# A change to a kernel

A Trainium2 kernel in raw Bass. Each change is traced through the code before it is run; then its result is given, and at the end why.

## The inputs

From the reference program:

~~~python
D_MODEL = 1024
BATCH = 1
SEQ = 1024
DEPTH = 1
DEC_BATCH = 1
DEC_SEQ = 256
PAST_LEN = 128
D_MIX = D_MODEL
HEAD_DIM = 64
D_ATTN = D_MIX // 2
N_HEADS = D_ATTN // HEAD_DIM
N_KV_HEADS = 2
Q_PER_KV = N_HEADS // N_KV_HEADS
D_KV = N_KV_HEADS * HEAD_DIM
D_CONV = D_MIX - D_ATTN
CONV_WIDTH = 31
CONV_PAD = CONV_WIDTH // 2
D_IN = D_ATTN + 2 * D_KV + 2 * D_CONV
N_EXPERTS = 16
CAPACITY_FACTOR = 2
D_EXPERT = D_MODEL
GRID_W = 64
ROPE_THETA = 10000.0
ROPE_AXIS_DIM = HEAD_DIM // 2
Q_BLOCK = 128
EPS = 1e-6
kernel_name = "hybrid_conformer_axialgqa_ec_moe_encoder"
_drawn_inputs = setup_inputs
def setup_inputs(seed: int = 0) -> dict:
    key = jax.random.key(seed)
    ks = jax.random.split(key, 24)
    f32 = jnp.float32
    nrm = lambda k, shape, sc: jax.random.normal(k, shape, f32) * sc
    D = D_MODEL
    return {
        "x_prompt": nrm(ks[0], (BATCH, SEQ, D), 1.0),
        "x_sample": nrm(ks[1], (DEC_BATCH, DEC_SEQ, D), 1.0),
        "c_prompt": nrm(ks[2], (BATCH, D), 1.0),
        "c_sample": nrm(ks[3], (DEC_BATCH, D), 1.0),
        "ada_w": nrm(ks[4], (DEPTH, D, 6 * D), 0.5 * D ** -0.5),
        "ada_b": nrm(ks[5], (DEPTH, 6 * D), 0.02),
        "norm_mix": 1.0 + nrm(ks[6], (DEPTH, D), 0.05),
        "w_in": nrm(ks[7], (DEPTH, D, D_IN), D ** -0.5),
        "q_norm": 1.0 + nrm(ks[8], (DEPTH, HEAD_DIM), 0.05),
        "k_norm": 1.0 + nrm(ks[9], (DEPTH, HEAD_DIM), 0.05),
        "conv_w": nrm(ks[10], (DEPTH, CONV_WIDTH, 1, D_CONV), CONV_WIDTH ** -0.5),
        "conv_b": nrm(ks[11], (DEPTH, D_CONV), 0.02),
        "conv_ln_g": 1.0 + nrm(ks[12], (DEPTH, D_CONV), 0.05),
        "conv_ln_b": nrm(ks[13], (DEPTH, D_CONV), 0.02),
        "w_out": nrm(ks[14], (DEPTH, D_MIX, D), D_MIX ** -0.5),
        "norm_ffn": 1.0 + nrm(ks[15], (DEPTH, D), 0.05),
        "w_router": nrm(ks[16], (DEPTH, D, N_EXPERTS), D ** -0.5),
        "w_gate": nrm(ks[17], (DEPTH, N_EXPERTS, D, D_EXPERT), D ** -0.5),
        "w_up": nrm(ks[18], (DEPTH, N_EXPERTS, D, D_EXPERT), D ** -0.5),
        "w_down": nrm(ks[19], (DEPTH, N_EXPERTS, D_EXPERT, D), D_EXPERT ** -0.5),
    }
def setup_inputs(seed=0):
    import zlib
    import numpy as np
    out = dict(_drawn_inputs(seed))
    spreads = {}
    factors = {'ada_b': 3.94,
     'norm_mix': 6.786,
     'q_norm': 8.0,
     'k_norm': 8.0,
     'conv_b': 8.0,
     'conv_ln_g': 7.046,
     'conv_ln_b': 8.0,
     'norm_ffn': 5.212}
    for name, (base, spread) in spreads.items():
        noise = np.random.default_rng([zlib.crc32(name.encode()), seed]).standard_normal(out[name].shape)
        drawn = base * np.exp(spread * noise) if base else spread * noise
        out[name] = __import__('jax').numpy.asarray(drawn.astype(out[name].dtype))
    for name, factor in factors.items():
        out[name] = (out[name] * factor).astype(out[name].dtype)
    return out
~~~

## The kernel

This version passes the check below. Parts that the changes do not touch are left out, as marked.

~~~python
from contextlib import ExitStack
import numpy as np
import concourse.bass as bass
from concourse import mybir
F32 = mybir.dt.float32
F32R = mybir.dt.float32r
U32 = mybir.dt.uint32
ACT = mybir.ActivationFunctionType
ALU = mybir.AluOpType
AX = mybir.AxisListType
P = 128
D = 1024
KC = D // P
SP_TOK, SS_TOK = 1024, 256
TOK = SP_TOK + SS_TOK
NT = TOK // P
NPAIR = NT // 2
HD = 64
NH = 8
NKV = 2
QPK = NH // NKV
DA = NH * HD
DKV = NKV * HD
DC = D - DA
CC = DC // P
TAPS = 31
# ... lines 27 to 36 left out
A_SAMPLE = PAD + SP_TOK + 2 * PAD
# ... lines 38 to 48 stand in the diff
ADA_SETS = ((SHIFT1, 4), (GATE1, 4), (SCALE2, 4))
ROW_C, ROW_NMIX, ROW_NFFN, ROW_CB, ROW_LG, ROW_LB, ROW_AB = 0, 16, 24, 32, 36, 40, 44
ROWS = ROW_AB + 48
def encoder_layer(nc, x_p, x_s, c_p, c_s, ada_w, ada_b, norm_mix, w_in, q_norm, k_norm, conv_w, conv_b,
# ... lines 53 to 57 left out
    small = base
    Z1 = small + 16384
    Z2 = Z1 + 81920
    Z3 = Z2 + 93184
    at = {"small": small}
    def put(name, shape, dt, offset):
        return nc.alloc_sbuf_tensor_at(name, shape, dt, offset=offset)
    def keep(name, shape, dt=F32):
# ... lines 66 to 70 left out
    ident = keep("ident", [P, P])
    ones = keep("ones", [P, P])
# ... lines 73 to 75 left out
    mod = keep("mod", [P, 6 * KC, 2])
    a1 = keep("a1", [P, KC, 2])
    a2 = keep("a2", [P, KC, 2])
    ss_x = keep("ss_x", [P, 2])
# ... lines 80 to 86 left out
    eps_col = keep("eps_col", [P, 1])
# ... lines 88 to 95 left out
    mod_rows = keep("mod_rows", [P, ADA_BLOCK])
    rope_c = put("rope_c", [P, 8, 2, HD], F32, at["small"])
    rope_s = put("rope_s", [P, 8, 2, HD], F32, at["small"] + 4096)
    gate1_row = put("gate1_row", [P, 2, D], F32, at["small"])
    assert at["small"] + 8192 <= Z1, at["small"] + 8192 - Z1
    x_in = put("x_in", [P, 2, D], F32, Z1)
    h_t = put("h_t", [P, 2, KC, 2 * P], F32, Z1 + 8192)
    w_in_sb = put("w_in_sb", [P, KC, D_IN], F32, Z1 + 24576)
    ada = [put(f"ada{k}", [P, 4 * ADA_BLOCK], F32, Z2 + 8192 * k if k < KC - 1 else Z1 + 8192) for k in range(KC)]
    rows = put("rows", [ROWS, P], F32, Z3)
# ... lines 106 to 128 stand in the diff
    mix_t = put("mix_t", [P, CC, TOK], F32, Z1 + 57344)
# ... lines 130 to 138 stand in the diff
    h2_t = put("h2_t", [P, KC, 2 * P], F32, Z2 + 65536)
    w_hi = put("w_hi", [P, KC, D], F32R, Z2)
# ... lines 141 to 147 stand in the diff
    LOW2 = 32
    RANKED = LOW2 + NE
    aff_h = put("aff_h", [P, HT, 3, NE], F32, Z2 + 87040)
# ... lines 151 to 163 left out
    STREAM = NPH * KC
    RING = STREAM // 2
# ... lines 166 to 174 left out
    x_lo = put("x_lo", [P, KC, P], F32R, Z3 + 12288)
    gate2_p = put("gate2_p", [P, D], F32, Z3 + 16384)
    hid = put("hid", [CAP_P, D], F32, Z2 + 65536)
# ... lines 178 to 190 stand in the diff
            return two[k // 2][:, k % 2, :]
        def sem(name):
            return ctx.enter_context(nc.semaphore(name))
# ... lines 194 to 200 left out
        x_loaded = sem("x_loaded")
# ... lines 202 to 211 left out
        mod_ready = sem("mod_ready")
# ... lines 213 to 215 left out
        x_squared = sem("x_squared")
# ... lines 217 to 231 left out
        rot1_ready = sem("rot1_ready")
# ... lines 233 to 239 stand in the diff
        q_copied = sem("q_copied")
# ... lines 241 to 251 left out
        centred = sem("centred")
        squared = sem("squared")
        var_ready = sem("var_ready")
        root_ready = sem("root_ready")
        inv_ready = sem("inv_ready")
        scaled = sem("scaled")
        conv_out = sem("conv_out")
# ... lines 259 to 264 left out
        mix_gated = sem("mix_gated")
# ... lines 266 to 307 left out
        chunk_used = sem("chunk_used")
# ... lines 309 to 318 left out
        y_p_ready = sem("y_p_ready")
# ... lines 320 to 326 stand in the diff
        pe_steps = sem("pe_steps")
# ... lines 328 to 341 left out
        order(("q", NPAIR - 1, 0), 3)
# ... lines 343 to 348 stand in the diff
        def a_cols(p):
            return A_SAMPLE if group(p) else A_PROMPT + 2 * P * p
# ... lines 351 to 365 left out
        def last_tile(i, l, first):
            j, t0, _, s0 = phases[i]
            if first:
# ... lines 369 to 379 stand in the diff
            for r, src, n in ((ROW_C, c_p[0], KC), (ROW_C + KC, c_s[0], KC), (ROW_NMIX, norm_mix[0], KC),
                              (ROW_NFFN, norm_ffn[0], KC), (ROW_CB, conv_b[0], CC), (ROW_LG, ln_g[0], CC),
                              (ROW_LB, ln_b[0], CC), (ROW_AB, ada_b[0], 6 * KC)):
                sp.dma_start(rows[r:r + n, :], src.rearrange("(k q) -> k q", q=P)).then_inc(rows_loaded, 16)
            sp.dma_start(taps_row[:, :], conv_w[0, :, 0, :]).then_inc(rows_loaded, 16)
# ... lines 385 to 387 left out
                return slice(P * c, P * c + ADA_BLOCK * n)
# ... lines 389 to 395 stand in the diff
                    sp.dma_start(sin_sb[:, :, :], rope_sin.rearrange("(t q) i -> q t i", q=P)).then_inc(gains_loaded, 16)
# ... lines 397 to 407 stand in the diff
            for k in range(KC):
                if k == 2:
                    sp.wait_ge(qkv_ready, 2 * NT)
                sp.dma_start(ada2[k][:, :], ada_view[k, :, ada_cols(1)]).then_inc(ada_loaded[k // 2], 16)
            for k in range(KC):
                if k < KC - 1:
                    sp.wait_ge(ada_used, (KC - 1) + k + 1)
                else:
# ... lines 416 to 422 stand in the diff
            down_view = w_down[0].rearrange("e (k q) n -> e q k n", q=P)
            def load_gate_up(e, h, before=None):
                for i in range(KC // 2):
                    if before is not None:
                        sp.wait_ge(chunk_used, before + KC * h + 2 * i + 2)
                    pair = slice(2 * i, 2 * i + 2)
                    sp.dma_start(raw[h][:, pair, 0:D // 2], gate_view[e, h, :, pair, :]).then_inc(raw_loaded[2 * h + i // 2], 16)
                    sp.dma_start(raw[h][:, pair, D // 2:D], up_view[e, h, :, pair, :]).then_inc(raw_loaded[2 * h + i // 2], 16)
            def load_down(e, before=None):
                for i in range(KC // 2):
                    if before is not None:
                        sp.wait_ge(chunk_used, before + 2 * KC + 2 * i + 2)
                    pair = slice(2 * i, 2 * i + 2)
# ... lines 436 to 462 left out
        def _(pool):
# ... lines 464 to 484 left out
            for q in range(NT):
# ... lines 486 to 489 left out
                pool.tensor_tensor(sq[:, :, :], qk[a][:, :, :], qk[a][:, :, :], ALU.mult).then_inc(sq_ready, 1)
# ... lines 491 to 497 stand in the diff
                        last = pool.tensor_tensor(out[:, h0:h0 + nh, :, b], even[:, h0:h0 + nh, :, 1 - b], t, ALU.mult)
# ... lines 499 to 506 left out
            j0, t0, _, _ = phases[0]
# ... lines 508 to 521 left out
            for span in range(len(SPANS)):
                pool.wait_ge(conv_done[span], CC * TAPS)
            pool.memset(aff_h[:, :, 1, :], 0.0).then_inc(padding_made, 1)
            for q in range(NT):
                p, a = q // 2, q % 2
# ... lines 527 to 537 stand in the diff
                pool.wait_ge(idx_copied, n)
                pool.sem_inc(pool_steps, 1)
# ... lines 540 to 571 left out
        def _(act):
# ... lines 573 to 576 left out
            def copy_rows(s):
                r = STRIP * ADA_SETS[s][1]
# ... lines 579 to 584 stand in the diff
                act.wait_ge(x_loaded, 16 * (p + 1))
# ... lines 586 to 594 stand in the diff
                n = turn_at["x", p] + i
                act.wait_ge(t_ready[n % 2], n // 2 + 1)
# ... lines 597 to 607 stand in the diff
                    src = bank(n % 2)[0:HD, :].rearrange("d (h q) -> d h q", h=4)
                    last = act.activation(q_st[0:HD, t, 4 * i:4 * i + 4, :], src, ACT.Copy)
# ... lines 610 to 614 left out
            def copies(p, a):
# ... lines 616 to 619 left out
                act.wait_ge(qkv_ready, 2 * q + 1)
# ... lines 621 to 627 stand in the diff
            def sigmoid(p, i):
# ... lines 629 to 663 left out
            def squares(s):
                for c in range(CC):
# ... lines 666 to 674 stand in the diff
                    act.activation(c_t[s][:, c, :], c_t[s][:, c, :], ACT.Silu, scale=cols[:, ROW_LG + c:ROW_LG + c + 1],
                                   bias=cols[:, ROW_LB + c:ROW_LB + c + 1]).then_inc(conv_out, 1)
# ... lines 677 to 688 stand in the diff
                act.activation(probs[:, h % 2, 0:P * nk], two[h % 2][:, :, :].rearrange("p b n -> p (b n)")[:, 0:P * nk], ACT.Exp,
                               bias=negmax[:, h:h + 1]).then_inc(probs_ready, 1)
# ... lines 691 to 702 left out
            def high_weights(k):
                act.wait_ge(w_out_loaded, 16)
                act.wait_ge(q_copied, SP_TOK // P * NKV * QPK)
                act.activation(w_hi[:, k, :], w_out_sb[:, k, :], ACT.Copy).then_inc(w_hi_ready, 1)
            def tile_high(q):
# ... lines 708 to 714 stand in the diff
            exponent(0, 0, phases[0][2])
            for i, (j, t0, nt, s0) in enumerate(phases):
                def soft(l, first, last):
                    n = (l + s0) * QPK
                    nxt_nk = nt if not last else phases[i + 1][2] if i + 1 < len(phases) else None
                    for h in range(QPK):
# ... lines 721 to 725 left out
                        if h == 2 and not (first and i == 0):
                            mix_out(*last_tile(i, l, first))
                if t0 == 0:
# ... lines 729 to 740 stand in the diff
                            high_weights(k)
                    if j == 1:
# ... lines 743 to 753 stand in the diff
# ... lines 754 to 789 left out
# ... lines 790 to 798 stand in the diff
            def split_high(e, c):
                ph, k = c // KC, c % KC
                act.wait_ge(raw_loaded[c // 4], (32 if ph == 2 else 64) * (e + 1))
                act.wait_ge(chunk_used, STREAM * e + c + 1)
                act.activation(high[c % RING][:, :], raw[ph][:, k, :], ACT.Copy).then_inc(hi_ready, 1)
# ... lines 804 to 815 left out
            def strips_x(e):
                act.wait_ge(xs_turned, e + 1)
                for k in range(KC):
                    last = act.activation(xs_t[:, k, :], bank(7)[:, CAP_S * k:CAP_S * (k + 1)], ACT.Identity,
                                          scale=a2[:, k, 1:2], bias=mod[:, SHIFT2 + k, 1:2])
# ... lines 821 to 824 left out
            act.wait_ge(mix_ready, NT)
            for c in range(5):
                split_high(0, c)
            for a in range(2):
                act.wait_ge(xn_stored[a], 16 * NPAIR)
# ... lines 830 to 835 stand in the diff
# ... lines 836 to 870 left out
        def _(pe):
# ... lines 872 to 878 left out
            def mod_step(s, k, w, loaded):
                if s == 0 and k == 0:
                    pe.wait_ge(silu_ready, 1)
                if s and k == 0:
                    pe.wait_ge(rows_copied, s)
                pe.wait_ge(ada_loaded[k // 2], 32 * loaded)
                for j in range(ADA_SETS[s][1]):
                    last = pe.matmul(bank(2)[STRIP * j:STRIP * (j + 1), :], silu_pad[:, k, :], w[:, ADA_BLOCK * j:ADA_BLOCK * (j + 1)],
                                     start=(k == 0), stop=(k == KC - 1))
                last.then_inc(rows_ready if k == KC - 1 else ada_used, 1)
# ... lines 889 to 975 left out
            pe.wait_ge(qkv_copied, 2 * NT)
# ... lines 977 to 1000 stand in the diff
                mod_step(2, k, ada2[k], 3)
            pe.wait_ge(mod_ready, 2)
# ... lines 1003 to 1013 stand in the diff
# ... lines 1014 to 1051 left out
            for i, (j, t0, nt, s0) in enumerate(phases):
# ... lines 1053 to 1070 left out
                    steps_of(pe, nt, attend)
# ... lines 1072 to 1087 stand in the diff
                    pe.wait_ge(mix_gated, q - 1)
                attn, conv = tile_parts(mix_lo, c_lo, q)
# ... lines 1090 to 1142 left out
            for i in range(HT):
                last = pe.transpose(bank(4)[0:RANKED, P * i:P * (i + 1)], aff_h[:, i, :, :].rearrange("p h e -> p (h e)"), ident[:, :])
            last.then_inc(aff_turned, 1)
# ... lines 1146 to 1159 stand in the diff
            turn_logits(NPAIR - 1, NPAIR)
            pe.wait_ge(aff_ready, 2)
            for t in range(SP_TOK // P, NT):
# ... lines 1163 to 1168 stand in the diff
            for i in range(2):
# ... lines 1170 to 1175 left out
            def chunk(e, c, s_hi_k, s_lo_k, b):
# ... lines 1177 to 1179 left out
                for h in range(2):
                    half = slice(512 * h, 512 * h + 512)
# ... lines 1182 to 1234 left out
            def expert(e, more):
# ... lines 1236 to 1270 left out
                for k in range(4, KC):
# ... lines 1272 to 1278 stand in the diff
            strips(0, 0)
# ... lines 1280 to 1283 left out
        def _(dve):
# ... lines 1285 to 1312 left out
            def mod_cols(s, turned=7):
                c0, nb = ADA_SETS[s]
                for j in range(nb):
                    c = c0 + 4 * j
                    bias = cols[:, ROW_AB + c:ROW_AB + c + 4].unsqueeze(2).to_broadcast([P, 4, 2])
# ... lines 1318 to 1322 left out
            def scale_of(out, norm_row, scale_col):
                gain = cols[:, norm_row:norm_row + KC].unsqueeze(2).to_broadcast([P, KC, 2])
                dve.scalar_tensor_tensor(out=out[:, :, :], in0=mod[:, scale_col:scale_col + KC, :], scalar=1.0, in1=gain,
                                         op0=ALU.add, op1=ALU.mult).then_inc(scale_ready, 1)
# ... lines 1327 to 1333 stand in the diff
                    k = 2 * i + c
                    last = dve.tensor_scalar(h_t[:, (p + 1) % 2, k, :], bank(n % 2)[:, 256 * c:256 * (c + 1)], a1[:, k, g:g + 1],
# ... lines 1336 to 1344 stand in the diff
                                             q_st[0:HD, t, 4 * i:4 * i + 4, :].bitcast(F32), ALU.subtract)
# ... lines 1346 to 1351 left out
            def qk_norm(q):
# ... lines 1353 to 1356 left out
                dve.reciprocal(rs_q[:, a, :], rt_q[:, a, :]).then_inc(q_recip, 1)
                dve.wait_ge(q_recip, q + 1)
                dve.tensor_tensor(qk[a][:, :, :], qk[a][:, :, :], rs_q[:, a, :].unsqueeze(2).to_broadcast([P, 10, HD]),
# ... lines 1360 to 1366 stand in the diff
                dve.tensor_tensor(qk[a][:, :, :], rot1[:, :, :], rot2[:, :, :], ALU.add).then_inc(rotated, 1)
# ... lines 1368 to 1374 stand in the diff
                if isinstance(k, int) and k == 0:
                    dve.tensor_scalar(c_t[s][:, c, :], a_t[:, c, o:o + n], taps[:, c, 0:1], cols[:, ROW_CB + c:ROW_CB + c + 1],
                                      ALU.mult, ALU.add).then_inc(conv_done[s], 1)
                else:
                    dve.wait_ge(conv_done[s], k * CC + (c + 1 - CC))
                    dve.scalar_tensor_tensor(out=c_t[s][:, c, :], in0=a_t[:, c, bass.ds(k + o, n)], scalar=taps[:, c, bass.ds(k, 1)],
                                             in1=c_t[s][:, c, :], op0=ALU.mult, op1=ALU.add).then_inc(conv_done[s], 1)
            def some_taps(s, first, last):
# ... lines 1383 to 1399 stand in the diff
                if p:
# ... lines 1401 to 1427 left out
                    low_out(NPAIR - 1, a, i)
# ... lines 1429 to 1464 stand in the diff
            scale_of(a2, ROW_NFFN, SCALE2)
# ... lines 1466 to 1478 left out
            def divide(step):
                dve.wait_ge(weighed, step * QPK + 2 * QPK)
                o = bank(6)[:, 0:QPK * (HD + 1)].rearrange("q (h d) -> q h d", h=QPK)
                dve.reciprocal(rsum[:, :, :], o[:, :, HD:HD + 1]).then_inc(sums_inverted, 1)
                dve.wait_ge(sums_inverted, step + 1)
# ... lines 1484 to 1510 stand in the diff
                    step_taps(0)
# ... lines 1512 to 1520 left out
                elif j == 0:
# ... lines 1522 to 1532 stand in the diff
                    low_weights(7)
# ... lines 1534 to 1551 left out
            def h2_out(p):
# ... lines 1553 to 1555 left out
                for i in range(1, 4, 2):
                    n = 4 * p + i
                    dve.wait_ge(t2_ready[n % 2], n // 2 + 1)
                    for c in range(2):
                        k = 2 * i + c
# ... lines 1561 to 1567 stand in the diff
            gate_mix(0)
# ... lines 1569 to 1745 left out
    row = (pos // 64).astype(np.float32)
# ... lines 1747 to 1760 left out
        args.append(nc.dram_tensor(name, a.shape, mybir.dt.from_np(a.dtype), kind="ExternalInput").ap())
    for name, shape in (("out_prompt", (1, SP_TOK, D)), ("out_sample", (1, SS_TOK, D))):
        args.append(nc.dram_tensor(name, shape, F32, kind="ExternalOutput").ap())
# ... lines 1764 to 1766 left out
~~~

## The check

Each version is built for the chip and then run in the instruction-level simulator with its race detector on. The run must end, and the outputs must be finite and agree with the reference within bounds. A version can fail by a data race, a semaphore race, a deadlock, NaN or inf, wrong values, a read of memory that it has not written, or a refusal by the build. The simulator fills memory that was never written with NaN and refuses most reads of bytes that still belong to an earlier tile.

## Change 1, to the kernel above

~~~diff
--- before.py
+++ after.py
@@ -38,11 +38,9 @@
 A_LEN = A_SAMPLE + SS_TOK + PAD
 A_ROW = A_LEN + 4
 C_SAMPLE = SP_TOK + 2 * PAD
-SPANS = ((0, SP_TOK // 2), (SP_TOK // 2, SP_TOK // 2), (C_SAMPLE, SS_TOK))
-SPAN = SP_TOK // 2
+FIRST = 3 * P
+SPANS = ((C_SAMPLE, SS_TOK), (0, FIRST), (FIRST, SP_TOK - FIRST))
 PROMPT_TILES = SP_TOK // P
-STEP_TAPS = 2
-assert STEP_TAPS * 2 * PROMPT_TILES >= TAPS
 SHIFT1, SCALE1, GATE1, SHIFT2, SCALE2, GATE2 = (i * KC for i in range(6))
 ADA_BLOCK = 512
 STRIP = 32
@@ -106,23 +104,23 @@
     taps_row = put("taps_row", [TAPS, DC], F32, Z3 + 512)
     gains = put("gains", [P, 2, HD], F32, Z3 + 2560)
     ngains = put("ngains", [P, 2, HD], F32, Z3 + 3072)
-    cos_sb = put("cos_sb", [P, 8, HD // 2], F32, Z1 + 16384)
-    sin_sb = put("sin_sb", [P, 8, HD // 2], F32, Z1 + 17408)
+    cos_sb = put("cos_sb", [P, 8, HD // 2], F32, Z3 + 4096)
+    sin_sb = put("sin_sb", [P, 8, HD // 2], F32, Z3 + 5120)
     q_st = put("q_st", [P, NT, NH, P], F32R, Z2)
     k_hi = put("k_hi", [P, NKV, TOK], F32R, Z2 + 40960)
     k_lo = put("k_lo", [P, NKV, TOK], F32R, Z2 + 51200)
     v_one = put("v_one", [P, NT, NKV, HD + 1], F32, Z2 + 61440)
     a_t = put("a_t", [P, CC, A_ROW], F32, Z2 + 71680)
-    junk = put("junk", [P, D], F32, Z3 + 4096)
-    qk = [put(f"qk{i}", [P, 10, HD], F32, Z3 + 8192 + 2560 * i) for i in range(2)]
-    sq = put("sq", [P, 10, HD], F32, Z3 + 13312)
+    junk = put("junk", [P, 2, 2, D], F32, Z1 + 8192)
+    qk = [put(f"qk{i}", [P, 10, HD], F32, Z3 + 10240 + 2560 * i) for i in range(2)]
+    sq = put("sq", [P, 10, HD], F32, Z3 + 15360)
     rot1 = sq
-    rot2 = put("rot2", [P, 10, HD], F32, Z3 + 15872)
-    sig = put("sig", [P, 2, 2 * P], F32, Z3 + 18432)
+    rot2 = put("rot2", [P, 10, HD], F32, Z3 + 17920)
+    sig = put("sig", [P, 2, 2 * P], F32, Z2 + 4096 * (SP_TOK // P - 2))
     ada2_at = [Z1, Z1 + 8192] + [Z1 + 32768 + 8192 * i for i in range(KC - 2)]
     ada2 = [put(f"ada2_{k}", [P, 4 * ADA_BLOCK], F32, ada2_at[k]) for k in range(KC)]
-    diag = [put(f"diag{i}", [P, 2, 4, P], F32, o) for i, o in enumerate((Z1 + 28672, Z3 + 16384))]
-    c_t = [put(f"c_t{i}", [P, CC, n], F32, Z3 + 8192 * i) for i, (_, n) in enumerate(SPANS)]
+    c_at = (Z3, Z3 + 4096, Z3 + 10240)
+    c_t = [put(f"c_t{i}", [P, CC, n], F32, c_at[i]) for i, (_, n) in enumerate(SPANS)]
     w_out_sb = put("w_out_sb", [P, KC, D], F32, Z1)
     probs = put("probs", [P, 2, SP_TOK], F32, Z1 + 32768)
     probs_t = put("probs_t", [P, KC, QPK, P], F32, Z1 + 40960)
@@ -130,9 +128,9 @@
     q_now = put("q_now", [P, 2, P], F32R, Z1 + 77824)
     out_rows = put("out_rows", [P, QPK, HD], F32, Z1 + 78848)
     rsum = put("rsum", [P, QPK, 1], F32, Z1 + 79872)
-    sq_c = [put(f"sq_c{i}", [P, CC, SPANS[i][1]], F32, o) for i, o in enumerate((Z1 + 16384, Z1 + 45056, Z2 + 88064))]
-    rt_c = [put(f"rt_c{i}", [P, SPANS[i][1]], F32, o) for i, o in enumerate((Z1 + 24576, Z1 + 53248, Z2 + 92160))]
-    rs_c = [put(f"rs_c{i}", [P, SPAN], F32, o) for i, o in enumerate((Z1 + 26624, Z1 + 55296))]
+    sq_c = [put(f"sq_c{i}", [P, CC, SPANS[i][1]], F32, o) for i, o in enumerate((Z1 + 16384, Z1 + 20480, Z1 + 45056))]
+    rt_c = [put(f"rt_c{i}", [P, SPANS[i][1]], F32, o) for i, o in enumerate((Z1 + 26624, Z1 + 27648, Z2 + 88064))]
+    rs_c = [put(f"rs_c{i}", [P, SPANS[i][1]], F32, o) for i, o in enumerate((Z1 + 29184, Z1 + 30208, Z2 + 90624))]
     x_again = put("x_again", [P, 2, D], F32, Z1 + 32768)
     x1 = put("x1", [P, 2, D], F32, Z1 + 40960)
     xn2 = put("xn2", [P, 2, D], F32, Z1 + 49152)
@@ -141,7 +139,7 @@
     w_lo = put("w_lo", [P, KC, D], F32R, Z1)
     s_hi = put("s_hi", [P, 2, KC, P], F32R, Z2 + 73728)
     mix_lo = put("mix_lo", [P, CC, TOK], F32R, Z1 + 57344)
-    c_lo = [put(f"c_lo{i}", [P, CC, n], F32R, Z3 + 8192 * i) for i, (_, n) in enumerate(SPANS)]
+    c_lo = [put(f"c_lo{i}", [P, CC, n], F32R, c_at[i]) for i, (_, n) in enumerate(SPANS)]
     logits_t = put("logits_t", [NE, TOK], F32, Z2 + 81920)
     HALF = SP_TOK // 2
     HT = HALF // P
@@ -178,13 +176,14 @@
     hid_hi = put("hid_hi", [P, KC, P], F32R, Z2 + 69632)
     hid_lo = put("hid_lo", [P, KC, P], F32R, Z2 + 73728)
     ye_p = put("ye_p", [CAP_P, D], F32, Z2 + 77824)
-    diag2 = put("diag2", [P, 2 * KC, P], F32, Z2 + 73728)
     xs_t = put("xs_t", [P, KC, CAP_S], F32, Z2 + 81920)
     hs_t = put("hs_t", [P, KC, CAP_S], F32, Z2 + 82944)
     hid_s = put("hid_s", [2 * CAP_S, 2, D // 4], F32, Z2 + 83968)
     ye_s = put("ye_s", [P, D // 4], F32, Z2 + 86016)
     sil_s = put("sil_s", [P, 2, D // 4], F32, Z2 + 88064)
     gate2_s = put("gate2_s", [P, D // 4], F32, at["small"])
+    bias_rows = put("bias_rows", [8, D // 4], F32, at["small"] + 8192)
+    assert at["small"] + 8192 + D <= Z1
     with ExitStack() as ctx:
         two = [ctx.enter_context(nc.psum_tensor(f"banks{2 * i}", [P, 2, 512], F32)) for i in range(4)]
         def bank(k):
@@ -233,7 +232,7 @@
         rot2_ready = sem("rot2_ready")
         rotated = sem("rotated")
         high_ready = sem("high_ready")
-        diag_ready = sem("diag_ready")
+        bias_rows_loaded = sem("bias_rows_loaded")
         gate_rows_ready = sem("gate_rows_ready")
         gate_rows_copied = sem("gate_rows_copied")
         conv_done = [sem(f"conv_done{s}") for s in range(len(SPANS))]
@@ -320,7 +319,6 @@
         y_s_ready = sem("y_s_ready")
         scattered = sem("scattered")
         ye_free = sem("ye_free")
-        diag2_made = sem("diag2_made")
         gate2_made = sem("gate2_made")
         gate2_ready = sem("gate2_ready")
         strip_no_made = sem("strip_no_made")
@@ -343,6 +341,10 @@
         order(("q", NPAIR - 1, 1), 3)
         def group(p):
             return 1 if p == NPAIR - 1 else 0
+        def pair(p):
+            return (p + NPAIR - 1) % NPAIR
+        def tile(q):
+            return 2 * pair(q // 2) + q % 2
         def x_rows(p):
             src = x_s[0] if group(p) else x_p[0, 2 * P * p:2 * P * (p + 1), :]
             return src.rearrange("(a q) d -> q a d", q=P)
@@ -369,11 +371,11 @@
                 pj, pt0, pnt, _ = phases[i - 1]
                 return s0 - 1, pt0 + pnt - 1, pj
             return l + (s0 - 1), l + (t0 - 1), j
-        MEAN_BANK = (0, 1, 3)
-        VAR_BANK = (1, 1, 3)
+        STAT_BANK = (((3, 0, SS_TOK),), ((6, 0, FIRST),), ((1, 0, 512), (3, 512, SP_TOK - FIRST)))
         def tile_parts(t_mix, t_c, q):
-            o = P * (q % (SPAN // P))
-            return t_mix[:, :, P * q:P * (q + 1)], t_c[q // (SPAN // P)][:, :, o:o + P]
+            s = 0 if q >= PROMPT_TILES else 1 if q < FIRST // P else 2
+            o = P * (q - (PROMPT_TILES, 0, FIRST // P)[s])
+            return t_mix[:, :, P * q:P * (q + 1)], t_c[s][:, :, o:o + P]
         block = ctx.enter_context(nc.Block())
         @block.sync
         def _(sp):
@@ -389,7 +391,7 @@
             for k in range(KC):
                 sp.dma_start(ada[k][:, :], ada_view[k, :, ada_cols(0)]).then_inc(ada_loaded[k // 2], 16)
                 if k == 3:
-                    sp.dma_start(x_in[:, :, :], x_rows(0)).then_inc(x_loaded, 16)
+                    sp.dma_start(x_in[:, :, :], x_rows(pair(0))).then_inc(x_loaded, 16)
                     sp.dma_start(gains[:, 0, :], q_norm[0].partition_broadcast(P)).then_inc(gains_loaded, 16)
                     sp.dma_start(gains[:, 1, :], k_norm[0].partition_broadcast(P)).then_inc(gains_loaded, 16)
                     sp.dma_start(cos_sb[:, :, :], rope_cos.rearrange("(t q) i -> q t i", q=P)).then_inc(gains_loaded, 16)
@@ -397,11 +399,13 @@
             w_view = w_in[0].rearrange("(k q) n -> q k n", q=P)
             sp.dma_start(w_in_sb[:, :, NQKV:], w_view[:, :, NQKV:]).then_inc(wu_loaded, 16)
             sp.dma_start(w_in_sb[:, :, 0:NQKV], w_view[:, :, 0:NQKV]).then_inc(wqkv_loaded, 16)
+            for r, c in ((0, GATE1), (4, GATE2)):
+                sp.dma_start(bias_rows[r:r + 4, :], ada_b[0, P * c:P * c + D].rearrange("(b n) -> b n", b=4)).then_inc(bias_rows_loaded, 16)
             sp.dma_start(router[:, :, :], w_router[0].rearrange("(k q) e -> q k e", q=P)).then_inc(router_loaded, 16)
             for p in range(1, NPAIR):
                 n = turn_at["x", p - 1] + 3
                 sp.wait_ge(t_ready[n % 2], n // 2 + 1)
-                sp.dma_start(x_in[:, :, :], x_rows(p)).then_inc(x_loaded, 16)
+                sp.dma_start(x_in[:, :, :], x_rows(pair(p))).then_inc(x_loaded, 16)
             n = turn_at["x", NPAIR - 1] + 3
             sp.wait_ge(t_ready[n % 2], n // 2 + 1)
             sp.wait_ge(qkv_ready, 2 * NT - 4)
@@ -416,7 +420,7 @@
                     sp.wait_ge(rows_ready, 2)
                 sp.dma_start(ada2[k][:, :], ada_view[k, :, ada_cols(2)]).then_inc(ada_loaded[k // 2], 16)
             sp.wait_ge(rows_ready, 3)
-            sp.wait_ge(scaled, CC)
+            sp.wait_ge(scaled, 2 * CC)
             sp.dma_start(w_out_sb[:, :, :], w_out[0].rearrange("(k q) n -> q k n", q=P)).then_inc(w_out_loaded, 16)
             gate_view = w_gate[0].rearrange("e (k q) (h n) -> e h q k n", q=P, h=2)
             up_view = w_up[0].rearrange("e (k q) (h n) -> e h q k n", q=P, h=2)
@@ -491,7 +495,7 @@
                 pool.wait_ge(q_normed, q + 1)
                 even = qk[a][:, :, :].rearrange("p h (i b) -> p h i b", b=2)
                 out = rot2[:, :, :].rearrange("p h (i b) -> p h i b", b=2)
-                tab = rope_s[:, q % 8, :, :].rearrange("p g (i b) -> p g i b", b=2)
+                tab = rope_s[:, tile(q) % 8, :, :].rearrange("p g (i b) -> p g i b", b=2)
                 for b in range(2):
                     for g, h0, nh in ((0, 0, NH), (1, NH, NKV)):
                         t = tab[:, g:g + 1, :, b].to_broadcast([P, nh, HD // 2])
@@ -527,11 +531,6 @@
                 pool.wait_ge(x_reloaded, 16 * (p + 1))
                 pool.wait_ge(mix_gated, q + 1)
                 pool.tensor_tensor(x1[:, a, :], x1[:, a, :], x_again[:, a, :], ALU.add).then_inc(x1_ready, 1)
-            pool.wait_ge(mix_gated, NT)
-            pool.wait_ge(mod_ready, 3)
-            for i in range(2 * KC):
-                pool.tensor_scalar(diag2[:, i, :], ident[:, :], mod[:, GATE2 + i % KC, i // KC:i // KC + 1], None,
-                                   ALU.mult).then_inc(diag2_made, 1)
             def fetch(e, n):
                 pool.tensor_copy(i_now[:, 0:1], i_top_p[:, bass.ds(e, 1)]).then_inc(idx_copied, 1)
                 pool.tensor_copy(i_now[0:CAP_S, 1:2], i_top_s[0:CAP_S, bass.ds(e, 1)]).then_inc(idx_copied, 1)
@@ -579,6 +578,8 @@
                 act.wait_ge(rows_ready, s + 1)
                 if s:
                     act.wait_ge(rows_turned, s)
+                if s == 2:
+                    act.wait_ge(gate_rows_ready, 4)
                 act.activation(mod_rows[0:r, :], bank(2)[0:r, :], ACT.Copy).then_inc(rows_copied, 1)
             copy_rows(0)
             def square_x(p):
@@ -586,9 +587,7 @@
                 if p:
                     act.wait_ge(x_recip, p)
                 for a in range(2):
-                    if p or a:
-                        act.wait_ge(x_squared, 2 * p + a)
-                    act.activation(junk[:, :], x_in[:, a, :], ACT.Square, accum_out=ss_x[:, a:a + 1]).then_inc(x_squared, 1)
+                    act.activation(junk[:, (p + 1) % 2, a, :], x_in[:, a, :], ACT.Square, accum_out=ss_x[:, a:a + 1]).then_inc(x_squared, 1)
                 act.wait_ge(x_squared, 2 * p + 2)
                 act.activation(rt_x[:, :], ss_x[:, :], ACT.Sqrt, scale=1.0 / D, bias=eps_col[:, :]).then_inc(x_root, 1)
             def x_out(p, i):
@@ -597,11 +596,11 @@
                 for c in range(2):
                     k = 2 * i + c
                     last = act.activation(h_t[:, (p + 1) % 2, k, :], bank(n % 2)[:, 256 * c:256 * (c + 1)], ACT.Identity,
-                                          scale=a1[:, k, group(p):group(p) + 1],
-                                          bias=mod[:, SHIFT1 + k, group(p):group(p) + 1])
+                                          scale=a1[:, k, group(pair(p)):group(pair(p)) + 1],
+                                          bias=mod[:, SHIFT1 + k, group(pair(p)):group(pair(p)) + 1])
                 last.then_inc(t_free[n % 2], 1)
             def high_out(p, a, i):
-                t = 2 * p + a
+                t = tile(2 * p + a)
                 n = turn_at["q", p, a] + i
                 act.wait_ge(t_ready[n % 2], n // 2 + 1)
                 if i < 2:
@@ -621,7 +620,7 @@
                 act.activation(qk[a][:, 0:NH, :], bank(4 + a).rearrange("p (h d) -> p h d", h=NH), ACT.Copy).then_inc(qkv_copied, 1)
                 act.wait_ge(qkv_ready, 2 * q + 2)
                 act.activation(qk[a][:, NH:NH + NKV, :], bank(6 + a)[:, 0:DKV].rearrange("p (h d) -> p h d", h=NKV), ACT.Copy)
-                act.activation(v_one[:, q, :, 0:HD], bank(6 + a)[:, DKV:2 * DKV].rearrange("p (h d) -> p h d", h=NKV),
+                act.activation(v_one[:, tile(q), :, 0:HD], bank(6 + a)[:, DKV:2 * DKV].rearrange("p (h d) -> p h d", h=NKV),
                                ACT.Copy).then_inc(qkv_copied, 1)
                 act.wait_ge(sq_summed, q + 1)
                 act.activation(rt_q[:, a, :], ss_q[:, a, :], ACT.Sqrt, scale=1.0 / HD, bias=eps_col[:, :]).then_inc(q_root, 1)
@@ -666,9 +665,10 @@
                     act.wait_ge(centred, CC * s + c + 1)
                     act.activation(sq_c[s][:, c, :], c_t[s][:, c, :], ACT.Square).then_inc(squared, 1)
             def root(s):
-                n = SPANS[s][1]
                 act.wait_ge(var_ready, s + 1)
-                act.activation(rt_c[s][:, :], bank(VAR_BANK[s])[:, 0:n], ACT.Sqrt, scale=1.0 / DC, bias=eps_col[:, :]).then_inc(root_ready, 1)
+                for b, c0, c1 in STAT_BANK[s]:
+                    last = act.activation(rt_c[s][:, c0:c1], bank(b)[:, 0:c1 - c0], ACT.Sqrt, scale=1.0 / DC, bias=eps_col[:, :])
+                last.then_inc(root_ready, 1)
             def silu_span(s):
                 for c in range(CC):
                     act.wait_ge(scaled, CC * s + c + 1)
@@ -677,12 +677,14 @@
             def gate_row_out(n):
                 act.wait_ge(gate_rows_ready, n + 1)
                 act.activation(gate1_row[:, n // 2, 512 * (n % 2):512 * (n % 2) + 512], bank(4 + n % 2), ACT.Copy).then_inc(gate_rows_copied, 1)
+            squares(0)
+            squares(1)
+            root(0)
+            root(1)
             copy_rows(1)
             for n in range(4):
                 gate_row_out(n)
             copy_rows(2)
-            squares(0)
-            root(0)
             act.sem_inc(turn_bank_free, 2)
             def exponent(n, h, nk):
                 act.wait_ge(max_ready, n + 1)
@@ -708,7 +710,7 @@
                 if q >= 2:
                     act.wait_ge(mix_ready, q - 1)
                 act.wait_ge(out_copied, (phases[1][3] + q if q < PROMPT_TILES else phases[3][3] + q - PROMPT_TILES) + 2)
-                act.wait_ge(conv_out, CC * (q // (SPAN // P) + 1))
+                act.wait_ge(conv_out, CC * (1 if q >= PROMPT_TILES else 2 if q < FIRST // P else 3))
                 attn, conv = tile_parts(mix_t, c_t, q)
                 act.activation(s_hi[:, q % 2, 0:CC, :], attn, ACT.Copy)
                 act.activation(s_hi[:, q % 2, CC:KC, :], conv, ACT.Copy).then_inc(s_hi_ready, 1)
@@ -729,12 +731,11 @@
                     steps_of(act, nt, soft)
                     if j == 0:
                         silu_span(0)
+                        silu_span(1)
                 else:
                     soft(0, True, False)
                     for k in range(3 if j == 0 else 2):
                         high_weights(6 * j + k)
-                    if j == 1:
-                        squares(2)
                     soft(1, False, True)
                     if j == 0:
                         for k in range(3, 6):
@@ -743,11 +744,9 @@
                         tile_high(0)
                         tile_high(1)
                     if j == 0:
-                        squares(1)
+                        squares(2)
             mix_out(*last_tile(len(phases) - 1, phases[-1][2], False))
-            root(1)
             root(2)
-            silu_span(1)
             silu_span(2)
             def norm2(q):
                 a = q % 2
@@ -790,9 +789,6 @@
             exp_logits(0, aff_h[:, :, 0:3:2, :])
             norm2(2 * NPAIR - 2)
             norm2(2 * NPAIR - 1)
-            act.wait_ge(gate2_made, 1)
-            act.activation(gate2_p[:, :], two[1][:, :, :].rearrange("p b n -> p (b n)"), ACT.Copy).then_inc(gate2_ready, 1)
-            act.activation(gate2_s[:, :], bank(1)[:, 0:D // 4], ACT.Copy).then_inc(gate2_ready, 1)
             h2_out(NPAIR - 1)
             logits_out(NPAIR - 1)
             exp_logits(1, aff_r[:, :, :])
@@ -830,6 +826,9 @@
                 act.wait_ge(y_stored[a], 16 * NPAIR)
             for c in range(5, KC):
                 split_high(0, c)
+            act.wait_ge(gate2_made, 1)
+            act.activation(gate2_p[:, :], two[1][:, :, :].rearrange("p b n -> p (b n)"), ACT.Copy).then_inc(gate2_ready, 1)
+            act.activation(gate2_s[:, :], bank(1)[:, 0:D // 4], ACT.Copy).then_inc(gate2_ready, 1)
             act.wait_ge(top_ready, 5)
             strips_x(0)
             x_high(0, 0)
@@ -977,24 +976,42 @@
             def mean(s):
                 for c in range(CC):
                     pe.wait_ge(conv_done[s], CC * (TAPS - 1) + c + 1)
-                    last = pe.matmul(bank(MEAN_BANK[s])[:, 0:SPANS[s][1]], ones[:, :], c_t[s][:, c, :], start=(c == 0), stop=(c == CC - 1))
+                    for b, c0, c1 in STAT_BANK[s]:
+                        last = pe.matmul(bank(b)[:, 0:c1 - c0], ones[:, :], c_t[s][:, c, c0:c1], start=(c == 0), stop=(c == CC - 1))
                 last.then_inc(mean_ready, 1)
             def variance(s):
                 pe.wait_ge(squared, CC * (s + 1))
                 for c in range(CC):
-                    last = pe.matmul(bank(VAR_BANK[s])[:, 0:SPANS[s][1]], ones[:, :], sq_c[s][:, c, :], start=(c == 0), stop=(c == CC - 1))
+                    for b, c0, c1 in STAT_BANK[s]:
+                        last = pe.matmul(bank(b)[:, 0:c1 - c0], ones[:, :], sq_c[s][:, c, c0:c1], start=(c == 0), stop=(c == CC - 1))
                 last.then_inc(var_ready, 1)
+            def mod_row(out, row, bias_row, c, n):
+                m = out.shape[0]
+                pe.matmul(out, ident[:, row:row + 1].to_broadcast([P, m]), mod_rows[:, c:c + n], start=True, stop=False)
+                for i in range(n // 256):
+                    last = pe.matmul(out[:, 256 * i:256 * (i + 1)], ident[0:8, bias_row + i:bias_row + i + 1].to_broadcast([8, m]),
+                                     bias_rows[:, :], start=False, stop=(i == n // 256 - 1))
+                return last
             def gate_row(n):
-                pe.wait_ge(diag_ready, 4 * n + 4)
+                g, half = n // 2, n % 2
                 if n >= 2:
                     pe.wait_ge(gate_rows_copied, n - 1)
-                for i in range(4):
-                    last = pe.matmul(bank(4 + n % 2)[:, P * i:P * (i + 1)], ones[:, :], diag[n // 2][:, n % 2, i, :], start=True, stop=True)
-                last.then_inc(gate_rows_ready, 1)
+                mod_row(bank(4 + n % 2), STRIP * half + g, 2 * half, 0, 512).then_inc(gate_rows_ready, 1)
             last_turn = n_turns[0] - 1
-            for k in range(KC):
+            mean(0)
+            mod_step(1, 0, ada2[0], 2)
+            mod_step(1, 1, ada2[1], 2)
+            mean(1)
+            for k in range(2, 4):
+                mod_step(1, k, ada2[k], 2)
+            variance(0)
+            for k in range(4, 6):
+                mod_step(1, k, ada2[k], 2)
+            variance(1)
+            for k in range(6, KC):
                 mod_step(1, k, ada2[k], 2)
             mod_turn(1, 7)
+            pe.wait_ge(bias_rows_loaded, 32)
             for n in range(4):
                 gate_row(n)
             for k in range(KC):
@@ -1003,11 +1020,8 @@
             mod_turn(2, 7)
             for n in (last_turn - 1, last_turn):
                 pe.wait_ge(t_free[n % 2], n // 2 + 1)
-            mean(0)
-            variance(0)
             pe.wait_ge(gate_rows_copied, 4)
-            pe.wait_ge(centred, CC)
-            pe.wait_ge(root_ready, 1)
+            pe.wait_ge(root_ready, 2)
             def scores(n, h, j, t0, nk, first=False):
                 pe.wait_ge(q_copied, n + 1)
                 if not first:
@@ -1072,16 +1086,14 @@
                 elif j == 0:
                     attend(0, True, False)
                     pe.wait_ge(probs_ready, s0 * QPK)
-                    mean(1)
+                    mean(2)
                     attend(1, False, True)
-                    mean(2)
                 else:
                     attend(0, True, False)
-                    variance(1)
+                    variance(2)
                     attend(1, False, True)
             weigh(HEADS_ALL - 1, STEPS - 1, QPK - 1, *phases[-1][0:3])
             turn_out(STEPS - 1)
-            variance(2)
             pe.wait_ge(probs_ready, HEADS_ALL)
             def project_out(q, half):
                 if q >= 2:
@@ -1146,14 +1158,6 @@
             project_out(2 * NPAIR - 2, 1)
             project_out(2 * NPAIR - 1, 0)
             project_out(2 * NPAIR - 1, 1)
-            pe.wait_ge(mix_gated, NT)
-            pe.wait_ge(diag2_made, 16)
-            for k in range(KC):
-                pe.matmul(two[1][:, k // 4, P * (k % 4):P * (k % 4 + 1)], ones[:, :], diag2[:, k, :], start=True, stop=True)
-            for k in range(KC):
-                last = pe.matmul(bank(1)[STRIP * (k // 2):STRIP * (k // 2 + 1), P * (k % 2):P * (k % 2 + 1)], ones[:, 0:STRIP],
-                                 diag2[:, KC + k, :], start=True, stop=True)
-            last.then_inc(gate2_made, 1)
             pe.wait_ge(aff_copied, 1)
             turn_x1(NPAIR - 1)
             route(NPAIR - 1)
@@ -1163,6 +1167,13 @@
                 o = 256 + P * (t - SP_TOK // P)
                 last = pe.transpose(bank(7)[0:NE, o:o + P], aff_r[:, t - SP_TOK // P, :], ident[:, :])
             last.then_inc(aff_turned, 1)
+            pe.sem_inc(chunk_used, RING)
+            pe.wait_ge(mix_gated, NT)
+            for h in range(2):
+                mod_row(two[1][:, h, :], STRIP * (2 + h), 4 + 2 * h, 0, 512)
+            for j in range(4):
+                last = mod_row(bank(1)[STRIP * j:STRIP * (j + 1), 0:256], STRIP * (2 + j // 2) + 1, 4 + j, 256 * (j % 2), 256)
+            last.then_inc(gate2_made, 1)
             pe.wait_ge(top_float, 4)
             for i in range(2):
                 pe.transpose(bank(0)[:, RANKED * i:RANKED * (i + 1)], top_p[:, i, :], ident[0:RANKED, 0:RANKED])
@@ -1272,7 +1283,6 @@
                     down(e, k)
             pe.wait_ge(top_ready, 5)
             pe.wait_ge(gate2_ready, 2)
-            pe.sem_inc(chunk_used, RING)
             turn_xs(0)
             turn_x_rows(0)
             pe.wait_ge(xs_scaled, 1)
@@ -1327,7 +1337,7 @@
             scale_of(a1, ROW_NMIX, SCALE1)
             dve.wait_ge(scale_ready, 1)
             def x_out(p, i):
-                g = group(p)
+                g = group(pair(p))
                 n = turn_at["x", p] + i
                 dve.wait_ge(t_ready[n % 2], n // 2 + 1)
                 for c in range(2):
@@ -1336,9 +1346,9 @@
                                              mod[:, SHIFT1 + k, g:g + 1], ALU.mult, ALU.add)
                 last.then_inc(t_free[n % 2], 1)
             def low_out(p, a, i):
-                t = 2 * p + a
+                t = tile(2 * p + a)
                 n = turn_at["q", p, a] + i
-                dve.wait_ge(high_ready, 3 * t + i + 1)
+                dve.wait_ge(high_ready, 3 * (2 * p + a) + i + 1)
                 if i < 2:
                     src = bank(n % 2)[0:HD, :].rearrange("d (h q) -> d h q", h=4)
                     last = dve.tensor_tensor(q_st[HD:P, t, 4 * i:4 * i + 4, :], src,
@@ -1360,7 +1370,7 @@
                                   ALU.mult).then_inc(q_normed, 1)
                 dve.wait_ge(q_normed, q + 1)
                 for g, h0, nh in ((0, 0, NH), (1, NH, NKV)):
-                    tab = rope_c[:, q % 8, g:g + 1, :].to_broadcast([P, nh, HD])
+                    tab = rope_c[:, tile(q) % 8, g:g + 1, :].to_broadcast([P, nh, HD])
                     dve.tensor_tensor(rot1[:, h0:h0 + nh, :], qk[a][:, h0:h0 + nh, :], tab, ALU.mult).then_inc(rot1_ready, 1)
                 dve.wait_ge(rot1_ready, 2 * q + 2)
                 dve.wait_ge(rot2_ready, q + 1)
@@ -1368,7 +1378,7 @@
             def gate_u(p, i):
                 n = CC * p + i
                 dve.wait_ge(sig_ready, n + 1)
-                dve.tensor_tensor(a_t[:, i, a_cols(p):a_cols(p) + 2 * P], bank(2 + n % 2)[:, 0:256], sig[:, n % 2, :],
+                dve.tensor_tensor(a_t[:, i, a_cols(pair(p)):a_cols(pair(p)) + 2 * P], bank(2 + n % 2)[:, 0:256], sig[:, n % 2, :],
                                   ALU.mult).then_inc(u_gated, 1)
             def tap(s, c, k):
                 o, n = SPANS[s]
@@ -1383,17 +1393,19 @@
                 for i in range(first, last):
                     tap(s, i % CC, i // CC)
             BESIDE = 40
+            S_TAPS, A_TAPS = ((0, 0), (0, 70), (70, 124), (124, 124), (124, 124)), ((0, 0), (0, 0), (0, 12), (12, 68), (68, 124))
             def beside(p, first, last):
-                if p >= NPAIR - 2:
-                    o = BESIDE * (p - NPAIR + 2)
-                    some_taps(0, o + first, o + last)
+                if p:
+                    todo = [(0, i) for i in range(*S_TAPS[p])] + [(1, i) for i in range(*A_TAPS[p])]
+                    n = len(todo)
+                    for s, i in todo[n * first // BESIDE:n * last // BESIDE]:
+                        tap(s, i % CC, i // CC)
             x_out(0, 1)
             x_out(0, 3)
             for p in range(NPAIR):
                 if p + 1 < NPAIR:
                     norm_x(p + 1)
-                if p == NPAIR - 2:
-                    dve.wait_ge(x_squared, NT)
+                if p == 1:
                     dve.wait_ge(fills_made, 6)
                 gate_u(p, 0)
                 beside(p, 0, 4)
@@ -1429,36 +1441,31 @@
             def centre(s):
                 dve.wait_ge(mean_ready, s + 1)
                 for c in range(CC):
-                    dve.scalar_tensor_tensor(out=c_t[s][:, c, :], in0=bank(MEAN_BANK[s])[:, 0:SPANS[s][1]], scalar=-1.0 / DC,
-                                             in1=c_t[s][:, c, :], op0=ALU.mult, op1=ALU.add).then_inc(centred, 1)
+                    for b, c0, c1 in STAT_BANK[s]:
+                        last = dve.scalar_tensor_tensor(out=c_t[s][:, c, c0:c1], in0=bank(b)[:, 0:c1 - c0], scalar=-1.0 / DC,
+                                                        in1=c_t[s][:, c, c0:c1], op0=ALU.mult, op1=ALU.add)
+                    last.then_inc(centred, 1)
             def scale_span(s):
-                n = SPANS[s][1]
                 dve.wait_ge(root_ready, s + 1)
-                if s == 2:
-                    dve.wait_ge(scaled, CC * s)
-                rs = rs_c[min(s, 1)]
-                dve.reciprocal(rs[:, 0:n], rt_c[s][:, :]).then_inc(inv_ready, 1)
+                dve.reciprocal(rs_c[s][:, :], rt_c[s][:, :]).then_inc(inv_ready, 1)
                 dve.wait_ge(inv_ready, s + 1)
                 dve.wait_ge(squared, CC * (s + 1))
                 for c in range(CC):
-                    dve.tensor_tensor(c_t[s][:, c, :], c_t[s][:, c, :], rs[:, 0:n], ALU.mult).then_inc(scaled, 1)
+                    dve.tensor_tensor(c_t[s][:, c, :], c_t[s][:, c, :], rs_c[s][:, :], ALU.mult).then_inc(scaled, 1)
             dve.wait_ge(u_gated, CC * NPAIR)
             dve.wait_ge(rotated, NT)
             n = n_turns[0] - 1
             dve.wait_ge(t_ready[n % 2], n // 2 + 1)
-            def gate_diag(n):
-                for i in range(4):
-                    k = GATE1 + 4 * (n % 2) + i
-                    dve.tensor_scalar(diag[n // 2][:, n % 2, i, :], ident[:, :], mod[:, k, n // 2:n // 2 + 1], None, ALU.mult).then_inc(diag_ready, 1)
-            some_taps(0, 2 * BESIDE, 100)
+            AHEAD = 7
+            centre(0)
+            some_taps(2, 0, 2 * CC)
+            centre(1)
+            scale_span(0)
+            some_taps(2, 2 * CC, 5 * CC)
             dve.wait_ge(rows_turned, 2)
             mod_cols(1)
-            dve.wait_ge(mod_ready, 2)
-            for n in range(4):
-                gate_diag(n)
-            some_taps(0, 100, CC * TAPS)
-            centre(0)
-            dve.wait_ge(gate_rows_ready, 4)
+            scale_span(1)
+            some_taps(2, 5 * CC, AHEAD * CC)
             dve.wait_ge(rows_turned, 3)
             mod_cols(2)
             dve.wait_ge(mod_ready, 3)
@@ -1484,27 +1491,33 @@
                 dve.tensor_tensor(out_rows[:, :, :], o[:, :, 0:HD], rsum[:, :, :].to_broadcast([P, QPK, HD]), ALU.mult).then_inc(out_divided, 1)
             maximum(0, 0, phases[0][2])
             maximum(1, 1, phases[0][2])
-            scale_span(0)
             for i, (j, t0, nt, s0) in enumerate(phases):
                 def between(l, first, last):
                     n = (l + s0) * QPK
                     nxt_nk = nt if not last else phases[i + 1][2] if i + 1 < len(phases) else None
-                    def chunks(s, k):
-                        for c in range(CC):
-                            tap(s, c, k)
+                    def chunks(k, c0, c1):
+                        for c in range(c0, c1):
+                            tap(2, c, k)
                     def step_taps(m):
                         if t0:
                             return
-                        k = STEP_TAPS * l + STEP_TAPS * PROMPT_TILES * j
-                        full = not (last and j == NKV - 1)
-                        if m == 0:
-                            chunks(1, k)
-                        elif m == 1:
-                            chunks(2, k)
-                            if full:
-                                chunks(2, k + 1)
-                        elif full:
-                            chunks(1, k + 1)
+                        if j == 0:
+                            k = 2 * l + AHEAD
+                            if m == 0:
+                                chunks(k, 0, 3)
+                            elif m == 1:
+                                chunks(k, 3, 4)
+                                chunks(k + 1, 0, 2)
+                            else:
+                                chunks(k + 1, 2, 4)
+                        else:
+                            k = l + (AHEAD + 2 * PROMPT_TILES)
+                            if m == 0:
+                                chunks(k, 0, 2)
+                            elif m == 1:
+                                chunks(k, 2, 3)
+                            else:
+                                chunks(k, 3, 4)
                     maximum(n + 2, 2, nt)
                     if not (first and i == 0):
                         divide(l + (s0 - 1))
@@ -1522,11 +1535,10 @@
                     between(0, True, False)
                     for k in range(3):
                         low_weights(k)
-                    centre(1)
+                    centre(2)
                     between(1, False, True)
                     for k in range(3, 6):
                         low_weights(k)
-                    centre(2)
                 else:
                     between(0, True, False)
                     low_weights(6)
@@ -1561,7 +1573,6 @@
                         last = dve.tensor_scalar(h2_t[:, k, :], bank(4 + n % 2)[:, 256 * c:256 * (c + 1)], a2[:, k, g:g + 1],
                                                  mod[:, SHIFT2 + k, g:g + 1], ALU.mult, ALU.add)
                     last.then_inc(t2_free[n % 2], 1)
-            scale_span(1)
             scale_span(2)
             dve.wait_ge(gate_rows_copied, 4)
             dve.wait_ge(scale_ready, 2)
~~~

### Trace

1. The diff in order.
- `SPANS` becomes sample 256, prompt 0–383, prompt 384–1023; `STEP_TAPS` goes.
- `cos_sb`, `sin_sb`, `junk`, `qk`, `sq`, `rot2`, `sig`, `c_t`, `sq_c`, `rt_c` and `rs_c` move; `diag` and `diag2` go; `bias_rows` is new, with its semaphore.
- `pair`/`tile` permute the input pairs, sample first.
- `STAT_BANK` uses banks 3, 6 and 1+3.
- SP loads `bias_rows`; w_out waits `scaled` 8.
- Pool loses `diag2`.
- ACT: `copy_rows(2)` gains a wait; the squares, roots, silus and gate2 copies move.
- PE: mean/variance interleave with `mod_step`; `mod_row` replaces the diag products; `sem_inc(chunk_used, RING)` moves earlier.
- DVE: taps are redistributed; `centre` and `scale_span` move.

2. Permutation. `pair(p)` gives 4,0,1,2,3 and `tile(q)` gives 8,9,0..7. Source rows, modulation group, `a_cols`, `q_st`, `v_one` and rope row all use it. Tiles 8 and 9 take rope rows 0 and 1. `high_ready` stays a count in processing order, `3 * (2 * p + a) + i + 1`. The numbering agrees.

3. Tap counts. Span 0 receives 0–69 at p=1 and 70–123 at p=2, making 124 = 4*31. Span 1 receives 12, 56 and 56, again 124. Span 2: k = 0..6 ahead; j=0 gives `2*l+7` and `2*l+8`, so 7,8 at l=0, 13,14 at l=3, and 21,22 at l=7; j=1 gives 23..30. All 31 taps appear once, four channels each. The wait `k * CC + (c + 1 - CC)` still names the channel's preceding tap.

4. Is tap input available? Span 0 reads the sample columns, gated at p=0; taps begin at p=1, behind `fills_made` 6. Span 1 needs tokens up to 398, which are pairs 0 and 1, processed at p=1 and 2. At p=2 there are 66 items and span 1's begin at item 54, hence late in that pair's 40 portions. Does DVE itself wait between `gate_u` and the read? The `qk_norm` work waits on its own later semaphores, such as `q_normed`; its place among the left-out loop lines is not visible. Span 2 follows `u_gated` 20.

5. Z3 bytes. `c_t[0]` is 0–4096, `c_t[1]` 4096–10240, `c_t[2]` 10240–20480. `qk`, `sq`, `rot2` occupy 10240–20480. Early taps touch only the first two, and span 2 starts after `rotated` NT and the last turn's `t_ready`, so its predecessors are read. `cos_sb` and `sin_sb` are at 4096–6144, under `c_t[1]`, first written at p=2; by then table-based rotation of p=0 must have completed. The exact table-building lines are left out.

6. `junk` now lies on `h_t`, slot `(p + 1) % 2`, the slot `x_out(p)` writes next. The scaled transposes depend on `x_root`, which waits `x_squared` 2p+2, so `x_out` follows `junk`. Does `square_x(p+1)` overwrite h of p-1 under PE? ACT's copies of p-1 wait for `qkv_ready`; they would close it if earlier in ACT's loop, whose order is left out. The two writes of a pair use separate `a` halves, so the removed wait has no bytes to protect.

7. `sig` is at Z2+24576, q_st tile 6, written by `high_out(4,0,·)`. That write waits a turn of rotated tile 8, hence DVE's addition. Whether `gate_u(4,3)` precedes that addition is in left-out lines; the last pair being tiles 6 and 7 makes this the only late writer.

8. Statistics of spans 0 and 1. `sq_c` 16384–26624, `rt_c` to 29184, `rs_c` to 31744 in Z1: between `ada2[1]`'s end at 16384 and `ada2[2]` at 32768. Old h and w_in readers precede PE's mean. w_out overwrites the range only after `scaled` 8 and `rows_ready` 3. Bank 6 follows `qkv_copied` 2*NT. Bank 3's last gate reader must precede `mean(0)`; the lines before it are left out, and bank 2's reuse by `mod_step` there needs the same drain.

9. Is there a cycle? PE means 0 and 1 need finished taps only. DVE `centre(0)`, then `centre(1)`, need only means. ACT squares both spans, PE varies both, then ACT roots. `scale_span(0)` comes after `centre(1)`, so ACT's `squares(1)` before `root(0)` is fed. `copy_rows(1)` follows `root(1)`, feeding `mod_turn(1,7)` and `gate_row`; `copy_rows(2)` waits four gate rows already copied by ACT. No cycle appears. Attention starts after `root_ready` 2 and `gate_rows_copied` 4, which frees banks 3, 6, 4, 5.

10. Span 2. Banks 1 and 3: sample scores have two key tiles, 256 columns, so stay in banks 0 and 2; `probs_ready` at `s0 * QPK` ends the prompt readers. `sq_c[2]` begins at Z1+45056, after sample `probs_t` chunks 0 and 1 (40960 + 2*2048). `rt_c[2]` and `rs_c[2]` fill Z2+88064–93184, ending at Z3, after all taps have read `a_t`. ACT reaches `tile_high(0)` only after `squares(2)`, so `s_hi` over `a_t` is ordered; its conv wait is `2*CC`, both finished spans. Tiles 3–7 wait `3*CC`.

11. `mod_row`. Set 1's strips 0,1 are gate1; set 2's strips 2,3 are gate2; row `STRIP*j+g` is selected by an identity column. The bias rows hold 256 each: GATE1 in 0–3, GATE2 in 4–7; `2*half+i`, `4+2*h+i` and `4+j` match. Start clears bits for the bank and quadrants written, as the Trainium skill's PSUM page states, and both bias pieces then accumulate on set columns. The four strips of bank 1 are separate quadrants. K is 128 or 8, both operands start at partition 0. Gate rows overwrite the rope tables: `variance(0)` waited on `centre(0)`, after `rotated` NT. The mod_rows overwrite is closed by `act.wait_ge(gate_rows_ready, 4)`.

12. `bias_rows` takes 1024 bytes after the 8192 of gate rows, asserted below Z1; PE waits `bias_rows_loaded` 32, two DMAs of 16.

13. Gate2. PE increments `chunk_used` by 12 before it waits for gates; ACT's chunks 5–7 need at most 8, then it copies gate2, so that wait cannot cycle with PE's `gate2_ready`. Is the early release unsafe for ring bytes? ACT waits `mix_ready` NT, then `xn_stored` and `y_stored`; ring addresses are left out. `gate2_p` overlaps `c_lo[2]`, and `gate2_s` overlaps gate1; `mix_gated` NT precedes both.

14. Weighing: no printed line yields a fault. The riskiest new access is the early `chunk_used` release, with `junk` on `h_t` next; the first is held by `mix_ready`/`xn_stored`/`y_stored`, the second by the copies' `qkv_ready` waits, subject to left-out order. The expected result is a clean run with matching outputs; a data race would be the likeliest alternative.

Verdict before the run: it passes the check (chance of passing: 73 in 100).

### Result

The version passed the check. It also gave the right result on a Trainium2 chip.

## Why change 1 passed

A near version deadlocked:

~~~text
DeadlockException: Deadlock detected!
simulate(): machine quiescent with 6 timeline(s) still parked — deadlock:
  Core 0: PE waits for ACT, ACT waits for PE.
  The program has branches, so an instruction said to be still to come may never run.
  Core 0: PE is stuck at I-4823 (EventSemaphore, just before kernel.py:1236): gate2_ready (Sem246) is 0 and must be >= 2. ACT I-1818 (Activation, kernel.py:830) would add 1, but comes 17 instructions after I-1791, where ACT is stuck; 1 more instruction would add to it.
[cut]
~~~

From that version to this one:

~~~diff
--- before.py
+++ after.py
@@ -1168,4 +1168,5 @@
                 last = pe.transpose(bank(7)[0:NE, o:o + P], aff_r[:, t - SP_TOK // P, :], ident[:, :])
             last.then_inc(aff_turned, 1)
+            pe.sem_inc(chunk_used, RING)
             pe.wait_ge(mix_gated, NT)
             for h in range(2):
@@ -1283,5 +1284,4 @@
             pe.wait_ge(top_ready, 5)
             pe.wait_ge(gate2_ready, 2)
-            pe.sem_inc(chunk_used, RING)
             turn_xs(0)
             turn_x_rows(0)
~~~

The easiest break was a cycle between PE and ACT. The kernel before change 1 made ACT's two `gate2_ready` increments right after `norm2(2 * NPAIR - 1)`, before any `split_high`. The change moves those copies behind `split_high(0, c)` for c = 0 to 7. `split_high` contains `act.wait_ge(chunk_used, STREAM * e + c + 1)`, so chunks 0 to 7 need counts 1 to 8.

In the near version PE reaches `pe.wait_ge(gate2_ready, 2)` before its own `pe.sem_inc(chunk_used, RING)`. PE then needs ACT's copies, and ACT needs PE's release. The message shows `gate2_ready` at 0 with 2 needed, and the first ACT adder, I-1818, 17 instructions after I-1791, where ACT is stuck. I-1791 is likely the `chunk_used` wait of chunk 0; the message does not name its semaphore.

Here the release stands after `last.then_inc(aff_turned, 1)`, ahead of the gate2 products and of the `gate2_ready` wait. ACT can pass its chunks, see `gate2_made` and make both copies. RING covers the 8 chunks if NPH is 3, as the three raw phases suggest; NPH's line is left out. The rule is from the code: an engine's queue must issue a release before a wait that depends on it.

The trace in hindsight. Step 13 decided it: PE adds to `chunk_used` before it waits for the gates, and chunks 5 to 7 need at most 8. Its "12" is an inference, since NPH is left out, though `ph == 2` and `2 * KC` fit three phases.

Step 7 is false twice. "a turn of rotated tile 8" is processing index 8, which `tile` maps to 6. "the only late writer" omits `low_out`, which writes partitions HD to P of the same tile, ordered by `high_ready`.

Step 14 says the release is "held by `mix_ready`/`xn_stored`/`y_stored`"; chunks 0 to 4 are split after `mix_ready` alone, and only 5 to 7 after all three.

Steps 4 to 8 and 13 rested partly on left-out lines; the simulator run reported no fault there.

To carry over. When a copy that feeds another engine's wait is moved behind semaphore waits on its own queue, check that the other engine issues the releases for those waits before it waits for that copy.
